# A change to a kernel

A Trainium2 kernel in Tile for eight cores. Each change is traced through the code before it is run; then its result is given, and at the end why.

## The inputs

From the reference program:

~~~python
D_MODEL = 1024
BATCH = 1
SEQ = 512
DEPTH = 2
H_ATTN = 8
D_ATTN = 64
ATTN_QK = H_ATTN * 2 * D_ATTN
ATTN_V = H_ATTN * 2 * D_ATTN
Q_BLOCK = 128
N_BUCKETS = 32
MAX_DISTANCE = 128
H_MLSTM = 4
DK_MLSTM = 128
DV_MLSTM = 256
MLSTM_QK = H_MLSTM * DK_MLSTM
MLSTM_V = H_MLSTM * DV_MLSTM
N_MLSTM_GATES = 4
CONV_WIDTH = 3
MLSTM_CHUNK = 64
D_FF = ((8 * D_MODEL // 3 + 255) // 256) * 256
EPS = 1e-6
SPLIT_SIZES = (ATTN_QK, ATTN_QK, ATTN_V, MLSTM_QK, MLSTM_QK, MLSTM_V, MLSTM_V,
               N_MLSTM_GATES * H_MLSTM, D_MODEL, D_MODEL)
D_IN = 2 * ATTN_QK + ATTN_V + 2 * MLSTM_QK + 2 * MLSTM_V + N_MLSTM_GATES * H_MLSTM + 2 * D_MODEL
kernel_name = 'hybrid_diffattn_mlstm_encoder'
_drawn_inputs = setup_float32
def setup_float32(seed: int = 0) -> dict:
    key = jax.random.key(0)
    ks = jax.random.split(key, 24)
    nrm = jax.random.normal
    D = D_MODEL
    def gain(k, n):
        return 1.0 + 0.05 * nrm(k, (DEPTH, n), jnp.float32)
    ib = 0.1 * nrm(ks[13], (DEPTH, 2, H_MLSTM), jnp.float32)
    fb = jnp.linspace(3.0, 6.0, H_MLSTM, dtype=jnp.float32) + 0.1 * nrm(ks[14], (DEPTH, 2, H_MLSTM), jnp.float32)
    return {
        'x': nrm(ks[0], (BATCH, SEQ, D), jnp.float32),
        'rel_bias': 0.5 * nrm(ks[1], (N_BUCKETS, H_ATTN), jnp.float32),
        'ln_mix_pre': gain(ks[2], D),
        'ln_mix_post': gain(ks[3], D),
        'ln_ffn_pre': gain(ks[4], D),
        'ln_ffn_post': gain(ks[5], D),
        'w_in': nrm(ks[6], (DEPTH, D, D_IN), jnp.float32) * D ** -0.5,
        'lambda_q1': 0.1 * nrm(ks[7], (DEPTH, D_ATTN), jnp.float32),
        'lambda_k1': 0.1 * nrm(ks[8], (DEPTH, D_ATTN), jnp.float32),
        'lambda_q2': 0.1 * nrm(ks[9], (DEPTH, D_ATTN), jnp.float32),
        'lambda_k2': 0.1 * nrm(ks[10], (DEPTH, D_ATTN), jnp.float32),
        'attn_subln': gain(ks[11], 2 * D_ATTN),
        'mlstm_conv': nrm(ks[12], (DEPTH, CONV_WIDTH, 2 * MLSTM_QK), jnp.float32) * CONV_WIDTH ** -0.5,
        'mlstm_gate_bias': jnp.concatenate([ib, fb], axis=1),
        'mlstm_norm': gain(ks[15], MLSTM_V),
        'w_branch_attn': nrm(ks[16], (DEPTH, ATTN_V, D), jnp.float32) * ATTN_V ** -0.5,
        'w_branch_mlstm': nrm(ks[17], (DEPTH, MLSTM_V, D), jnp.float32) * MLSTM_V ** -0.5,
        'w_out': nrm(ks[18], (DEPTH, D, D), jnp.float32) * D ** -0.5,
        'w_gate_up': nrm(ks[19], (DEPTH, D, 2 * D_FF), jnp.float32) * D ** -0.5,
        'w_down': nrm(ks[20], (DEPTH, D_FF, D), jnp.float32) * D_FF ** -0.5,
    }
def setup_float32(seed=0):
    import zlib
    import numpy as np
    out = dict(_drawn_inputs(seed))
    spreads = {}
    factors = {'lambda_q2': 3.392}
    for name, (base, spread) in spreads.items():
        noise = np.random.default_rng([zlib.crc32(name.encode()), seed]).standard_normal(out[name].shape)
        drawn = base * np.exp(spread * noise) if base else spread * noise
        out[name] = __import__('jax').numpy.asarray(drawn.astype(out[name].dtype))
    for name, factor in factors.items():
        out[name] = (out[name] * factor).astype(out[name].dtype)
    return out
def setup_inputs():
    return {k: jnp.asarray(v).astype(jnp.bfloat16) for k, v in setup_float32(0).items()}
~~~

## The kernel

This version passes the check below. Parts that the changes do not touch are left out, as marked.

~~~python
import math
from contextlib import nullcontext
import numpy as np
import ml_dtypes
import concourse.bass as bass
from concourse import mybir
BF = mybir.dt.bfloat16
F32 = mybir.dt.float32
I32 = mybir.dt.int32
ALU = mybir.AluOpType
ACT = mybir.ActivationFunctionType
CORES = ("core_a", "core_b", "hbm")
GROUPS = [list(range(8))]
DEPTH = 2
NH = 2
HT = 256
TOK = 32
# ... lines 18 to 36 left out
def kernel(tc, ins, outs):
# ... lines 38 to 61 left out
    with (
        tc.sbuf_pool(name="const", bufs=1) as cp,
        tc.sbuf_pool(name="wts", bufs=1) as wp,
        tc.sbuf_pool(name="act", bufs=1) as ap_,
# ... lines 66 to 69 left out
    ):
        xr = ap_.tile([64, 1024], BF, name="xr")
        for hf in range(NH):
            nc.sync.dma_start(out=xr[hf * 32 : hf * 32 + 32, :], in_=ins["x"][0, bass.ds(pid_s * TOK + hf * HT, TOK), :])
        LN = ("ln_mix_pre", "ln_mix_post", "ln_ffn_pre", "ln_ffn_post")
# ... lines 75 to 85 left out
        def alloc_in(l):
            w = {}
            for nm in ("aq", "ak", "mq", "mk"):
# ... lines 89 to 103 left out
        def load_qk(l, w, names):
            src = {"aq": win(l, 0), "ak": win(l, 1024), "mq": win(l, 3072, hd), "mk": win(l, 3584, hd)}
            for nm in names:
                nc.sync.dma_start(out=w[nm][:], in_=src[nm])
        def alloc_mix(l, w):
            for nm in ("ga", "gm", "bra", "brm"):
                w[nm] = wp.tile([128, 8, 128], BF, name=f"w_{nm}{l}", tag=f"w_{nm}")
            w["out"] = wp.tile([128, 1024], BF, name=f"w_out{l}", tag="w_out")
        def load_mix(l, w, names):
            src = {
                "ga": win(l, 6160), "gm": win(l, 7184),
# ... lines 115 to 118 left out
            for nm in names:
                nc.sync.dma_start(out=w[nm][:], in_=src[nm])
# ... lines 121 to 129 left out
        def holds(w, names, src):
            for nm in names:
                if nm == "out":
                    spots = [w[nm][0:1, 0:1]]
                else:
                    at = {"tok": (0, 128, 256), "gu": (0, 352)}.get(nm, (0,))
                    spots = [w[nm][0:1, 0, c : c + 1] for c in at]
                    if nm == "dn":
                        spots.append(w[nm][0:1, 2, 0:1])
                for spot in spots:
                    nc.gpsimd.tensor_copy(spot, src)
        W = [alloc_in(0), alloc_in(1) if False else None]
        load_tok(0, W[0])
        for n_, nm in enumerate(LN[1:]):
            nc.scalar.dma_start(out=vecs_r[n_ * 16 : n_ * 16 + 16, :], in_=ins[nm][:, :].rearrange("l (k p) -> (l k) p", p=128))
        nc.scalar.dma_start(out=vecs_r[60:62, :], in_=ins["mlstm_norm"][:, :])
        nc.scalar.dma_start(out=vecs_r[62:64, :], in_=ins["attn_subln"][:, :])
        conv_in = ins["mlstm_conv"].rearrange("l t c -> (l t) c")
        nc.sync.dma_start(out=vecs_r[48:54, :], in_=conv_in[:, bass.ds(hd * 128, 128)])
        nc.sync.dma_start(out=vecs_r[54:60, :], in_=conv_in[:, bass.ds(hd * 128 + 512, 128)])
        gbr = cp.tile([1, DEPTH * 4], BF, name="gbr")
        nc.scalar.dma_start(out=gbr[:], in_=ins["mlstm_gate_bias"][:, :, :].rearrange("l g o -> o (l g)"))
        rb = cp.tile([32, 1], BF, name="rb")
        nc.scalar.dma_start(out=rb[:], in_=ins["rel_bias"][:, :])
        onehot = cp.tile([32, 1024], BF, name="onehot")
        nc.scalar.dma_start(out=onehot[:], in_=c_oh[:, :])
        cf = cp.tile([128, 4, 128], F32, name="cf")
        ident = cf[:, 0, :]
        ones_f = cf[:, 3, :]
        lamr = cp.tile([1, 4, DEPTH * 64], BF, name="lamr")
        for n_, nm in enumerate(("lambda_q1", "lambda_k1", "lambda_q2", "lambda_k2")):
            nc.scalar.dma_start(out=lamr[:, n_, :], in_=ins[nm][:, :].rearrange("(o l) d -> o (l d)", o=1))
        ones_b = cp.tile([128, 128], BF, name="ones_b")
        nc.vector.memset(ones_b[:], 1.0)
        mean_b = cp.tile([128, 128], BF, name="mean_b")
        nc.vector.memset(mean_b[:], 1.0 / 1024)
        one = cp.tile([128, 1], F32, name="one")
        nc.vector.memset(one[:], 1.0)
        onesr = cp.tile([1, 128], F32, name="onesr")
        nc.vector.memset(onesr[:], 1.0)
        epsr = cp.tile([1, TOK], F32, name="epsr")
        nc.vector.memset(epsr[:], EPS)
        xT = [ap_.tile([128, 8, TOK], F32, name=f"xT{hf}") for hf in range(NH)]
        vec0 = cp.tile([128, 16], F32, name="vec0")
        vecs = cp.tile([128, 64], F32, name="vecs")
        def gvec(nm, l):
            n_ = LN.index(nm)
            return vec0[:, l * 8 : l * 8 + 8] if n_ == 0 else vecs[:, (2 * n_ - 2 + l) * 8 : (2 * n_ - 2 + l) * 8 + 8]
        def rsqrt_of(dst, m, n, tag):
            P = dst.shape[0]
            y = wk.tile([P, n], F32, name=f"rs_y{tag}")
            t = wk.tile([P, n], F32, name=f"rs_t{tag}")
            nc.vector.tensor_scalar(y[:].bitcast(I32), m.bitcast(I32), -0.5, float(0x5F370000), op0=ALU.mult, op1=ALU.add)
            nc.vector.scalar_tensor_tensor(t[:], y[:], 0.6155076480504195, y[:], op0=ALU.mult, op1=ALU.mult)
            nc.vector.tensor_tensor(t[:], t[:], m, op=ALU.mult)
            nc.vector.scalar_tensor_tensor(t[:], t[:], -2.0450783982827136, t[:], op0=ALU.add, op1=ALU.mult)
            nc.vector.scalar_tensor_tensor(dst, t[:], 1.8799081414701022, y[:], op0=ALU.add, op1=ALU.mult)
        def rsqrt(dst, src, scale, n, tag):
            m = wk.tile([dst.shape[0], n], F32, name=f"rs_m{tag}")
            nc.vector.tensor_scalar(m[:], src, scale, EPS, op0=ALU.mult, op1=ALU.add)
            rsqrt_of(dst, m[:], n, tag)
        def bc_t(ap2):
            return ap2.unsqueeze(2).to_broadcast([128, 8, TOK])
        def bc_k(ap2):
            return ap2.unsqueeze(1).to_broadcast([128, 8, TOK])
        def normed(src3, g, dst, hook=None):
            sq = wk.tile([128, 8, TOK], BF, name="nsq")
            nc.vector.tensor_tensor(sq[:], src3, src3, op=ALU.mult)
            ps = pav.tile([128, TOK], F32, name="av")
            nc.tensor.matmul(ps[:], onesr[:], epsr[:], start=True, stop=False)
            for k in range(8):
                nc.tensor.matmul(ps[:], mean_b[:], sq[:, k, :], start=False, stop=(k == 7))
            t = wk.tile([128, 8, TOK], F32, name="pn")
            nc.vector.tensor_tensor(t[:], src3, bc_t(g), op=ALU.mult)
            if hook is not None:
                hook()
            r = wk.tile([128, TOK], F32, name="nr")
            rsqrt_of(r[:], ps[:], TOK, "n")
            nc.vector.tensor_tensor(dst, t[:], bc_k(r[:]), op=ALU.mult)
        def post_norm(yT, hf, g, padded=None):
            t = wk.tile([128, 8, TOK], F32, name="pn2")
            normed(yT[:], g, t[:])
            if padded is None:
                nc.vector.tensor_tensor(xT[hf][:], xT[hf][:], t[:], op=ALU.add)
            else:
                z = padded[:]
# ... lines 216 to 224 stand in the diff
                waits = []
                for (d, x), recv in zip(pairs, cc.sems):
                    inc = cc.remote_dma_broadcast_einops(d, x, remote_sem=recv, repeat="R p f -> S p R f")
                    waits.append((cc, recv, inc, d))
            def wait():
# ... lines 230 to 255 stand in the diff
            v0ps = psc.tile([128, 16], BF, name="s")
            xtp = psc.tile([128, 8, 64], BF, name="s")
            for k in range(8):
                nc.tensor.transpose(xtp[:, k, :], xr[:, k * 128 : (k + 1) * 128], IDB[0:64, 0:64])
            nc.tensor.transpose(v0ps[:], vec0_r[:], IDB[0:16, 0:16])
# ... lines 261 to 271 stand in the diff
            rest = ("aq", "ak", "brm", "bra", "ga", "gm", "out", "gu", "dn")
            holds(W[0], rest, cur[1][0:1, 0, 0, 0:1])
            load_qk(0, W[0], ("aq", "ak"))
            nc.sync.dma_start(out=cf[:], in_=c_f[:, :, :])
            fix_gates(W[0])
            vps = psc.tile([128, 64], BF, name="s")
            nc.tensor.transpose(vps[:], vecs_r[:], IDB[0:64, 0:64])
            nc.vector.tensor_copy(vecs[:], vps[:])
        xz = []
        for hf in range(NH):
            t = cp.tile([128, 8, 128], BF, name=f"xz{hf}")
            nc.gpsimd.memset(t[:], 0.0)
            xz.append(t)
        zi = cp.tile([128, 4, 33], F32, name="zi")
        nc.vector.memset(zi[:], 0.0)
        ex = cp.tile([128, 2, 4], F32, name="ex")
        nc.vector.memset(ex[:], 0.0)
        M = cp.tile([33, 512], BF, name="M")
        nc.vector.memset(M[:], 0.0)
        vM = cp.tile([128, 4, 129], BF, name="vM")
        nc.vector.memset(vM[:, :, 128:129], 1.0)
        raws = []
        for nm in ("mqp", "mkp"):
            t = cp.tile([128, 514], BF, name=nm)
            nc.vector.memset(t[:, 0:1], 0.0)
            nc.vector.memset(t[:, 513:514], 0.0)
            raws.append(t)
        def inproj(l):
            w = W[l]
            a = dict(
                qT=ap_.tile([128, 512], BF, name="qT"), kT=ap_.tile([128, 512], BF, name="kT"),
                vA=ap_.tile([128, 4, 128], BF, name="vA"), sgo=ap_.tile([128, 4, 132], F32, name="sgo"),
                G=ap_.tile([128, 4, 4], F32, name="G"),
                tga=ap_.tile([128, 512], BF, name="tga"), tgm=ap_.tile([128, 512], BF, name="tgm"),
            )
            def copy(on_act, dst, src):
                if on_act:
                    nc.scalar.activation(dst, src, ACT.Copy)
                else:
                    nc.vector.tensor_copy(dst, src)
            def proj_steps(nm, hf, ps):
                def step(k):
                    return lambda: nc.tensor.matmul(
                        ps, w[nm][:, k, :], flat(cur[hf])[:, :, k], start=(k == 0), stop=(k == 7)
                    )
                return [step(k) for k in range(8)]
            def projT(nm, hf):
                ps = pp.tile([128, HT], F32, name="pp")[:]
                for step in proj_steps(nm, hf, ps):
                    step()
                return ps
            def tok_steps(b, ps):
                hf, b2 = divmod(b, 2)
                def step(k):
                    def go():
                        lhs = flat(cur[hf])[:, b2 * 128 : b2 * 128 + 128, k]
                        nc.tensor.matmul(ps, lhs, w["tok"][:, k, 0 : ps.shape[1]], start=(k == 0), stop=(k == 7))
                        if k == 0 and hf == 0:
                            nc.tensor.matmul(
                                ps[:, 384:388], ones_b[0:1, :], gbr[:, 4 * l : 4 * l + 4], start=False, stop=False,
                                skip_group_check=True,
                            )
                    return go
                return [step(k) for k in range(8)]
            def tok_evac(b, ps, on_act):
                if b < 2:
                    copy(True, a["G"][:, b, :], ps[:, 384:388])
                nc.scalar.activation(a["sgo"][:, b, 0 : ps.shape[1] - 256], ps[:, 256:], ACT.Tanh, scale=0.5)
                copy(on_act, vM[:, b, 0:128], ps[:, 128:256])
                copy(on_act, a["vA"][:, b, :], ps[:, 0:128])
            def tok(b):
# ... lines 343 to 346 left out
            def raw(n_, hf):
                copy(True, raws[n_][:, 1 + hf * HT : 1 + (hf + 1) * HT], projT(("mq", "mk")[n_], hf))
            def qk_evac(nm, hf, ps, on_act):
                copy(on_act, a["qT" if nm == "aq" else "kT"][:, hf * HT : (hf + 1) * HT], ps)
            def aq(hf):
                qk_evac("aq", hf, projT("aq", hf), True)
            def ak(hf):
                qk_evac("ak", hf, projT("ak", hf), True)
            def gates0():
                ps = pav.tile([128, 2, 4], F32, name="av")
                for b2 in range(2):
                    for k in range(8):
                        lhs = flat(cur[1])[:, b2 * 128 : b2 * 128 + 128, k]
# ... lines 360 to 380 left out
            a["qm"] = ap_.tile([128, 512], BF, name="qm")
            a["km"] = ap_.tile([128, 512], BF, name="km")
            def conv(n_, hf):
# ... lines 384 to 391 left out
                dst = (a["qm"], a["km"])[n_]
                def silu():
                    nc.vector.scalar_tensor_tensor(
                        dst[:, lo:hi], th[:, 0 : hi - lo], 1.0, c[:], op0=ALU.add, op1=ALU.mult
                    )
                return silu
            def gates_out(hf, which):
                sl = slice(hf * HT, (hf + 1) * HT)
                nm, dst = (("ga", a["tga"]), ("gm", a["tgm"]))[which]
                nc.scalar.activation(dst[:, sl], projT(nm, hf), ACT.Tanh, scale=0.5)
# ... lines 402 to 407 left out
            def gates3():
                F = a["F"]
                a_c = ap_.tile([128, 2, 4], F32, name="a_c")
                Fs = ap_.tile([128, 2, 4], F32, name="Fs")
# ... lines 412 to 419 left out
            a.update(gates0=gates0, gates_out=gates_out, gates1=gates1, gates2=gates2, gates3=gates3, conv=conv, projT=projT, tok=tok, raw=raw, aq=aq, ak=ak, log_gates=log_gates)
# ... lines 421 to 434 left out
        with tc.manual_schedule(**ordered):
# ... lines 436 to 457 left out
            load_mix(0, W[0], ("ga", "gm", "brm", "bra", "out"))
            load_ffn(0, W[0])
# ... lines 460 to 463 left out
            A["aq"](0)
            A["ak"](0)
# ... lines 466 to 489 left out
        for l in range(DEPTH):
            w = W[l]
            nxt = l + 1 < DEPTH
# ... lines 493 to 496 left out
            def att_mm(qb, pool, name):
                NMX[qb] = []
                for c in range(2):
# ... lines 500 to 504 left out
                    NMX[qb].append(s)
            def att_max(qb):
                P[qb] = ap_.tile([128, 2, 512], BF, name=f"p{qb}")
# ... lines 508 to 522 left out
            def att_t(qb):
                p, sm = P[qb], SM[qb]
                rr = ap_.tile([128, 2], F32, name=f"rr{qb}")
# ... lines 526 to 552 left out
            aG = [ap_.tile([128, 8, HT], BF, name=f"aG{hf}") for hf in range(NH)]
            def att_piece(hf):
                ors = wk.tile([128, 2], F32, name="ors")
                rsqrt(ors[:], OSS[hf][:], 1.0 / 128, 2, "o")
                tp2 = pp.tile([128, 2, 128], BF, name="pp")
                for b2 in range(2):
                    o, rr = O[hf * 2 + b2]
                    an = wk.tile([128, 128], BF, name="an")
                    nc.vector.tensor_scalar(an[:], o[:], rr[:, 0:1], ors[:, b2 : b2 + 1], op0=ALU.mult, op1=ALU.mult)
                    nc.tensor.transpose(tp2[:, b2, :], an[:], IDB)
                aT = wk.tile([128, HT], BF, name="aT")
                nc.scalar.activation(
                    aT[:], tp2[:].rearrange("p a b -> p (a b)"), ACT.Copy, scale=subln[:, l : l + 1]
                )
                return aG[hf][:], aT[:]
            order = tc.manual_schedule(**ordered)
            order.__enter__()
# ... lines 570 to 576 left out
            S = {}
            for silu in A["silu"]:
                silu()
            for jb in (1, 2, 0, 3):
                pool, name = (pav, "av") if jb == 3 else (psc, "s")
                S[jb] = pool.tile([128, 512], F32, name=name)
            def scores(jb):
                nc.tensor.matmul(S[jb][:], km[:, jb * 128 : (jb + 1) * 128], qm[:], start=True, stop=True)
# ... lines 585 to 587 left out
            fl = ap_.tile([128, 2, 4], F32, name="fl")
            def max_rows(d):
                nc.tensor.matmul(mb[d][:], ones_b[32 * d : 32 * d + 1, :], M[32 * d : 32 * d + 1, :], start=True, stop=True)
            def mask(d, jb):
                nc.tensor.matmul(
                    mb[d][:, jb * 128 : jb * 128 + 128], IDB, maskt[:, d, :], start=False, stop=True, skip_group_check=True
                )
            WT = {}
            def span(d, jb):
                return slice(jb * 128, 512) if d == 0 else slice(0, jb * 128 + 128)
            def weights_exp(d, jb):
                WT[d] = wk.tile([128, 512], F32, name=f"wt{d}")
                full = span(d, jb)
                nc.scalar.activation(WT[d][:, full], mb[d][:, full], ACT.Exp, scale=-1.0, bias=a_c[:, d, jb : jb + 1])
            def weights_mul(d, jb):
                full = span(d, jb)
                wst = ap_.tile([128, 512], BF, name=f"ws{d}{jb}")
                nc.vector.scalar_tensor_tensor(
                    wst[:, full], S[jb][:, full], 0.25 * 128 ** -0.5, WT[d][:, full], op0=ALU.mult, op1=ALU.mult
                )
                ws[d][jb] = wst
            gates_out = A["gates_out"]
            late = pav.tile([128, 512], F32, name="av")
            tok2 = late[:, 0:384]
            qk1 = [late[:, 0:HT], late[:, HT : 2 * HT]]
            fill = A["tok_steps"](2, tok2) + A["tok_steps"](3, spare[:, 0:384])
            fill += A["proj_steps"]("aq", 1, qk1[0]) + A["proj_steps"]("ak", 1, qk1[1])
            fill = iter(fill)
            def filler(n):
                for _ in range(n):
                    next(fill)()
            max_rows(0)
            mask(0, 0)
            filler(6)
            weights_exp(0, 0)
            max_rows(1)
            mask(1, 3)
            scores(0)
            scores(3)
            weights_exp(1, 3)
            weights_mul(0, 0)
            mask(0, 1)
            filler(2)
            scores(1)
            scores(2)
            weights_exp(0, 1)
            A["tok_evac"](2, tok2, False)
            weights_mul(1, 3)
            mask(1, 2)
            filler(4)
            weights_exp(1, 2)
            weights_mul(0, 1)
            mask(0, 2)
            filler(4)
            weights_exp(0, 2)
            weights_mul(1, 2)
            mask(1, 1)
            cps = spare[:, 384:512].bitcast(BF).rearrange("p (b c) -> p b c", b=4)
            for b in range(4):
                nc.tensor.transpose(cps[:, b, 0:33], M[:, b * 128 : (b + 1) * 128], IDB[0:33, 0:33])
            filler(4)
            weights_exp(1, 1)
            weights_mul(0, 2)
            mask(0, 3)
            filler(4)
            weights_exp(0, 3)
            A["tok_evac"](3, spare[:, 0:384], False)
            A["qk_evac"]("aq", 1, qk1[0], True)
            weights_mul(1, 1)
            mask(1, 0)
            filler(8)
            weights_exp(1, 0)
            nc.vector.tensor_tensor(fl[:], cps[:, :, 0:33:32].rearrange("p b d -> p d b"), Fs[:], op=ALU.add)
            weights_mul(0, 3)
# ... lines 662 to 667 stand in the diff
            den2 = wk.tile([128, 4, 2], F32, name="den2")
            AV = [None] * 4
            for ib, pool, name in ((3, pp, "pp"), (0, pav, "av"), (2, pp, "pp"), (1, pav, "av")):
                av = pool.tile([128, 2, 129], F32, name=name)
                isl = slice(ib * 128, ib * 128 + 128)
                for d in range(2):
                    js = list(range(0, ib + 1)) if d == 0 else list(range(3, ib - 1, -1))
                    for n_, jb in enumerate(js):
                        nc.tensor.matmul(
                            av[:, d, :], ws[d][jb][:, isl], vM[:, jb, :], start=(n_ == 0), stop=(n_ == len(js) - 1)
                        )
                AV[ib] = av
            att_mm(0, psc, "s")
            GT = {}
            def gate_mm(nm, hf, pool, name):
                ps = pool.tile([128, HT], F32, name=name)
                for step in A["proj_steps"](nm, hf, ps[:]):
                    step()
                GT[nm, hf] = ps
            def gate_tanh(nm, hf):
                dst = tga if nm == "ga" else tgm
                nc.scalar.activation(dst[:, hf * HT : (hf + 1) * HT], GT[nm, hf][:], ACT.Tanh, scale=0.5)
            gate_mm("ga", 0, pp, "pp")
            gate_mm("gm", 0, pav, "av")
            order4 = (3, 0, 2, 1)
            hts, hus = [None] * 4, [None] * 4
            for pr in (order4[0:2], order4[2:4]):
                dcol = {ib: AV[ib][:, :, 128:129].rearrange("p a b -> p (a b)") for ib in pr}
                for ib in pr:
                    nc.vector.scalar_tensor_tensor(den2[:, ib, :], dcol[ib], -1.0, fl[:, :, ib], op0=ALU.mult, op1=ALU.max)
                for ib in pr:
                    nc.vector.tensor_tensor(den[:, ib, :], den2[:, ib, :], dcol[ib], op=ALU.max)
                for ib in pr:
                    nc.vector.reciprocal(den[:, ib, :], den[:, ib, :])
                for ib in pr:
                    hts[ib] = ap_.tile([128, 128], F32, name=f"ht{ib}")
                    nc.scalar.activation(hts[ib][:], AV[ib][:, 0, 0:128], ACT.Copy, scale=den[:, ib, 0:1])
            for ib in order4:
                hu = ap_.tile([128, 128], F32, name=f"hu{ib}")
                nc.vector.scalar_tensor_tensor(
                    hu[:], AV[ib][:, 1, 0:128], den[:, ib, 1:2], hts[ib][:], op0=ALU.mult, op1=ALU.add
                )
# ... lines 710 to 717 stand in the diff
            att_mm(1, psc, "s")
            gate_mm("ga", 1, pav, "av")
            att_mm(2, pp, "pp")
# ... lines 721 to 736 stand in the diff
            att_t(0)
            att_t(1)
            att_v(0)
            wait_ss()
            pair = wk.tile([128, 1, 4], F32, name="pair")
            nc.vector.scalar_tensor_tensor(
                pair[:], ssG[:, bass.ds(hd_v * 2, 1), :], EPS, ssG[:, bass.ds(hd_v * 2 + 1, 1), :],
                op0=ALU.add, op1=ALU.add,
            )
            hrs = wk.tile([128, 4], F32, name="hrs")
            rsqrt_of(hrs[:], pair[:, 0, :], 4, "h")
            att_v(1)
            mT = wk.tile([128, NH, HT], BF, name="mT")
            hn = wk.tile([128, 4, 128], BF, name="hn")
            def mix_m(hf):
                pm_ = pp.tile([128, HT], F32, name="pp")
                for k in range(8):
                    nc.tensor.matmul(pm_[:], w["brm"][:, k, :], mG[hf][:, k, :], start=(k == 0), stop=(k == 7))
                return pm_
            def mix_a(hf):
                pa_ = pp.tile([128, HT], F32, name="pp")
                for k in range(8):
                    nc.tensor.matmul(pa_[:], w["bra"][:, k, :], aG[hf][:, k, :], start=(k == 0), stop=(k == 7))
                return pa_
            def m_piece(hf):
                tp2 = pp.tile([128, 2, 128], BF, name="pp")
                for b in (hf * 2, hf * 2 + 1):
                    nc.vector.tensor_scalar(hn[:, b, :], hm[:, b, :], hrs[:, b : b + 1], None, op0=ALU.mult)
                    nc.tensor.transpose(tp2[:, b % 2, :], hn[:, b, :], IDB)
                nc.scalar.activation(
                    mT[:, hf, :], tp2[:].rearrange("p a b -> p (a b)"), ACT.Copy, scale=mnorm[:, l : l + 1]
                )
                return mG[hf][:], mT[:, hf, :]
            wait_m0 = send(*m_piece(0))
            warm(4, psc, "s")
            att_max(2)
# ... lines 773 to 779 stand in the diff
            pm_ = mix_m(0)
            att_v(2)
            wait_a0()
            def evac_part(dst, ps, m2, act_only=False):
                if act_only or m2 % 2 == 0:
                    nc.scalar.activation(dst, ps, ACT.Copy, scale=0.5)
                else:
                    nc.vector.tensor_scalar(dst, ps, 0.5, None, op0=ALU.mult)
            def mix_merge(hf, pa_, pm_):
                sl = slice(hf * HT, (hf + 1) * HT)
                t1 = wk.tile([128, HT], F32, name="mg1")
                t2 = wk.tile([128, HT], F32, name="mg2")
                mg = wk.tile([128, HT], BF, name="mg")
                nc.vector.scalar_tensor_tensor(t2[:], tgm[:, sl], 1.0, pm_[:], op0=ALU.add, op1=ALU.mult)
                nc.vector.scalar_tensor_tensor(t1[:], tga[:, sl], 1.0, pa_[:], op0=ALU.add, op1=ALU.mult)
# ... lines 795 to 810 stand in the diff
                act = ACTS[hf]
                for m in ms:
                    n_ = 128 if m < 2 else 96
                    pg = pp.tile([128, HT], F32, name="pp")
                    pu = pp.tile([128, HT], F32, name="pp")
                    for off, ps in ((0, pg), (352, pu)):
                        for k in range(8):
                            nc.tensor.matmul(
                                ps[0:n_, :], w["gu"][:, k, off + m * 128 : off + m * 128 + n_], flat(hG)[:, :, k],
                                start=(k == 0), stop=(k == 7),
                            )
                    th = wk.tile([128, HT], BF, name="ffth")
                    t1 = wk.tile([128, HT], F32, name="fft1")
                    nc.scalar.activation(th[0:n_, :], pg[0:n_, :], ACT.Tanh, scale=0.5)
                    nc.vector.scalar_tensor_tensor(
                        t1[0:n_, :], th[0:n_, :], 1.0, pg[0:n_, :], op0=ALU.add, op1=ALU.mult
                    )
# ... lines 828 to 836 stand in the diff
                        mm = m2 * 2 + m
                        for k in range(3):
                            n_ = 128 if k < 2 else 96
                            nc.tensor.matmul(
# ... lines 841 to 893 stand in the diff
                    for q in range(4):
                        nc.tensor.matmul(
                            ops_[:, c * 128 : c * 128 + 128], xz[hf][:, 2 * q + c, :], IDB, start=(q == 0), stop=(q == 3)
# ... lines 897 to 925 stand in the diff
                A["aq"](0)
                A["ak"](0)
                log_set()
                warm(3)
                g1()
                rest = ("brm", "bra", "out", "gu", "dn")
                holds(W[l + 1], rest, cur[1][0:1, 0, 0, 0:1])
                load_mix(l + 1, W[l + 1], ("brm", "bra", "out"))
# ... lines 934 to 946 stand in the diff
~~~

## The check

Each version is built for the chip and then run in the instruction-level simulator with its race detector on. The run must end, and the outputs must be finite and agree with the reference within bounds. A version can fail by a data race, a semaphore race, a deadlock, NaN or inf, wrong values, a read of memory that it has not written, or a refusal by the build. The simulator fills memory that was never written with NaN and refuses most reads of bytes that still belong to an earlier tile. Tile gives a tile its slot at its first write; tiles of one tag take their slots in the order in which the code first writes them, while other ready work may be reordered; a deadlock over slots is found when the kernel is built.

## Change 1, to the kernel above

~~~diff
--- before.py
+++ after.py
@@ -216,9 +216,9 @@
                 dst = bass.AP(tensor=z.tensor, offset=z.offset, ap=[list(z.ap[0]), [257, 4], [128, 2], [4, TOK]])
                 x4, t4 = (v[:].rearrange("p (q c) t -> p q c t", c=2) for v in (xT[hf], t))
                 nc.vector.tensor_tensor(dst, x4, t4, op=ALU.add)
-        def pre_norm(hf, g):
+        def pre_norm(hf, g, hook=None):
             ho = wk.tile([128, TOK, 8], BF, name="hown")
-            normed(xT[hf][:], g, ho[:].rearrange("p t k -> p k t"))
+            normed(xT[hf][:], g, ho[:].rearrange("p t k -> p k t"), hook)
             return ho
         def gather_start(*pairs, stream=None):
             with tc.collective(replica_groups=GROUPS, shared_outs=[d for d, _ in pairs], sems=len(pairs), stream=stream) as cc:
@@ -230,26 +230,36 @@
                 for cc, recv, inc, d in waits:
                     cc.wait_inc(recv, inc, acquire=[d])
             return wait
-        def gather_h(hf, ho, name):
-            t = ap_.tile([128, 8, TOK, 8], BF, name=name, tag=f"hG{hf}")
-            return t, gather_start((t[:].rearrange("p r t k -> p r (t k)"), ho[:].rearrange("p t k -> p (t k)")))
-        def rs_start(dst, src, hf):
-            with tc.collective(
-                replica_groups=GROUPS, shared_outs=[dst], shared_ins=[src], sems=1, stream=f"rs{hf}"
-            ) as cc:
-                (recv,) = cc.sems
-                inc = cc.remote_dma_broadcast_einops(
+        class Exchange:
+            def __init__(self, outs_, ins_, stream):
+                self.block = tc.collective(
+                    replica_groups=GROUPS, shared_outs=outs_, shared_ins=ins_, sems=len(outs_), stream=stream
+                )
+                self.cc = self.block.__enter__()
+                self.sems = iter(self.cc.sems)
+            def gather(self, dst, src):
+                recv = next(self.sems)
+                inc = self.cc.remote_dma_broadcast_einops(dst, src, remote_sem=recv, repeat="R p f -> S p R f")
+                return lambda: self.cc.wait_inc(recv, inc, acquire=[dst])
+            def reduce(self, dst, src):
+                recv = next(self.sems)
+                inc = self.cc.remote_dma_broadcast_einops(
                     dst, src.rearrange("p m (s t) -> p m s t", s=8), remote_sem=recv,
                     reduce="R p m S t -> S p m t", op=ALU.add,
                 )
-            return lambda: cc.wait_inc(recv, inc, acquire=[dst], acquire_for_writing=[src])
+                return lambda: self.cc.wait_inc(recv, inc, acquire=[dst], acquire_for_writing=[src])
+            def gather_h(self, t, ho):
+                return self.gather(t[:].rearrange("p r t k -> p r (t k)"), ho[:].rearrange("p t k -> p (t k)"))
+            def close(self):
+                self.block.__exit__(None, None, None)
+        def h_tile(name, hf):
+            return ap_.tile([128, 8, TOK, 8], BF, name=f"{name}{hf}", tag=f"{name}{hf}")
         def warm(n, pool=pav, name="av"):
             ps = pool.tile([128, 512], F32, name=name)
             for _ in range(n):
                 nc.tensor.matmul(ps[:], IDB, tbias[:, 0:512], start=True, stop=True)
         def flat(t):
             return t[:].rearrange("p r t k -> p (r t) k")
-        cur = [None, None]
         alloc_mix(0, W[0])
         alloc_ffn(0, W[0])
         with tc.manual_schedule(**ordered):
@@ -261,11 +271,14 @@
             nc.vector.tensor_copy(xT[0][:], xtp[:, :, 0:32])
             nc.vector.tensor_copy(vec0[:], v0ps[:])
             ho = pre_norm(0, gvec("ln_mix_pre", 0))
-            cur[0], wait0 = gather_h(0, ho, "hG0_0")
+            cur = [h_tile("hG", hf) for hf in range(NH)]
+            start = Exchange([t[:].rearrange("p r t k -> p r (t k)") for t in cur], [], None)
+            wait0 = start.gather_h(cur[0], ho)
             nc.vector.tensor_copy(xT[1][:], xtp[:, :, 32:64])
             ho = pre_norm(1, gvec("ln_mix_pre", 0))
+            wait1 = start.gather_h(cur[1], ho)
+            start.close()
             wait0()
-            cur[1], wait1 = gather_h(1, ho, "hG0_1")
             holds(W[0], ("mq", "mk"), cur[0][0:1, 0, 0, 0:1])
             load_qk(0, W[0], ("mq", "mk"))
             wait1()
@@ -662,6 +675,17 @@
             weights_mul(1, 0)
             A["qk_evac"]("ak", 1, qk1[1], True)
             nc.scalar.activation(fl[:], fl[:], ACT.Exp, scale=-1.0)
+            ssG = ap_.tile([128, 8, 4], F32, name="ssG")
+            mG = [ap_.tile([128, 8, HT], BF, name=f"mG{hf}") for hf in range(NH)]
+            hG2 = [h_tile("hH", hf) for hf in range(NH)]
+            part = [ap_.tile([128, 8, HT], BF, name=f"part{hf}") for hf in range(NH)]
+            yT = [ap_.tile([128, 8, TOK], BF, name=f"yT{hf}") for hf in range(NH)]
+            mixes = Exchange(
+                [ssG[:], mG[0][:], aG[0][:], mG[1][:], yT[0][:], aG[1][:], hG2[0][:].rearrange("p r t k -> p r (t k)"), yT[1][:],
+                 hG2[1][:].rearrange("p r t k -> p r (t k)")],
+                [part[0][:], part[1][:]], "m",
+            )
+            send = mixes.gather
             hm = ap_.tile([128, 4, 128], BF, name="hm")
             hss = ap_.tile([128, 4], F32, name="hss")
             den = wk.tile([128, 4, 2], F32, name="den")
@@ -710,8 +734,7 @@
                 hj = wk.tile([128, 128], BF, name="oj")
                 nc.scalar.activation(hj[:], hu[:], ACT.Square, scale=1.0 / 16, accum_out=hss[:, ib : ib + 1])
                 hus[ib] = hu
-            ssG = ap_.tile([128, 8, 4], F32, name="ssG")
-            wait_ss = gather_start((ssG[:], hss[:]))
+            wait_ss = send(ssG[:], hss[:])
             gate_tanh("ga", 0)
             att_max(0)
             gate_tanh("gm", 0)
@@ -721,16 +744,6 @@
             gate_mm("gm", 1, psc, "s")
             for ib in range(4):
                 nc.vector.scalar_tensor_tensor(hm[:, ib, :], sgo[:, ib, 0:128], 1.0, hus[ib][:], op0=ALU.add, op1=ALU.mult)
-            mG = [ap_.tile([128, 8, HT], BF, name=f"mG{hf}") for hf in range(NH)]
-            exchange = tc.collective(
-                replica_groups=GROUPS, shared_outs=[mG[0][:], aG[0][:], mG[1][:]], sems=3, stream="m"
-            )
-            cc = exchange.__enter__()
-            recvs = iter(cc.sems)
-            def send(dst, src):
-                recv = next(recvs)
-                inc = cc.remote_dma_broadcast_einops(dst, src, remote_sem=recv, repeat="R p f -> S p R f")
-                return lambda: cc.wait_inc(recv, inc, acquire=[dst])
             att_max(1)
             gate_tanh("ga", 1)
             gate_tanh("gm", 1)
@@ -773,7 +786,6 @@
             wait_a0 = send(*att_piece(0))
             att_mm(3, psc, "s")
             wait_m1 = send(*m_piece(1))
-            exchange.__exit__(None, None, None)
             att_t(2)
             att_max(3)
             wait_m0()
@@ -795,16 +807,14 @@
                 nc.vector.tensor_tensor(mg[:], t1[:], t2[:], op=ALU.add)
                 return mg
             def mix_out(hf, mg):
-                part = ap_.tile([128, 8, HT], BF, name=f"part{hf}")
                 for m2 in range(4):
                     ps = pp.tile([128, 2, HT], F32, name="pp")
                     for m in range(2):
                         mm = m2 * 2 + m
                         nc.tensor.matmul(ps[:, m, :], w["out"][:, mm * 128 : (mm + 1) * 128], mg[:], start=True, stop=True)
-                    evac_part(part[:, m2 * 2 : m2 * 2 + 2, :], ps[:], m2)
-                yT = ap_.tile([128, 8, TOK], BF, name=f"yT{hf}")
-                return yT, rs_start(yT[:], part[:], hf)
-            ACTS, PART = {}, {}
+                    evac_part(part[hf][:, m2 * 2 : m2 * 2 + 2, :], ps[:], m2, hf == 1)
+                return mixes.reduce(yT[hf][:], part[hf][:])
+            ACTS = {}
             def ffn_up(hf, hG, ms):
                 if 0 in ms:
                     ACTS[hf] = wk.tile([128, 3, HT], BF, name="ffact")
@@ -828,9 +838,6 @@
                     nc.vector.tensor_tensor(act[0:n_, m, :], t1[0:n_, :], pu[0:n_, :], op=ALU.mult)
             def ffn_down(hf, ms):
                 act = ACTS[hf]
-                if 0 in ms:
-                    PART[hf] = ap_.tile([128, 8, HT], BF, name=f"part{hf}")
-                part = PART[hf]
                 for m2 in ms:
                     ps = pp.tile([128, 2, HT], F32, name="pp")
                     for m in range(2):
@@ -841,53 +848,58 @@
                                 ps[:, m, :], w["dn"][0:n_, k, mm * 128 : (mm + 1) * 128], act[0:n_, k, :],
                                 start=(k == 0), stop=(k == 2),
                             )
-                    evac_part(part[:, m2 * 2 : m2 * 2 + 2, :], ps[:], m2, hf == 1)
+                    evac_part(part[hf][:, m2 * 2 : m2 * 2 + 2, :], ps[:], m2, hf == 1)
                 if 3 in ms:
-                    yT = ap_.tile([128, 8, TOK], BF, name=f"yT{hf}")
-                    return yT, rs_start(yT[:], part[:], hf)
-            hG2 = [None, None]
+                    return ffns.reduce(yT[hf][:], part[hf][:])
             pa_ = mix_a(0)
             att_t(3)
             mg = mix_merge(0, pa_, pm_)
             att_v(3)
-            y0, w0 = mix_out(0, mg)
-            wait_a1 = gather_start(att_piece(1), stream="m")
+            w0 = mix_out(0, mg)
+            wait_a1 = send(*att_piece(1))
             wait_m1()
             pm_ = mix_m(1)
+            warm(6)
+            w0()
+            post_norm(yT[0], 0, gvec("ln_mix_post", l))
             wait_a1()
-            w0()
-            y1, w1 = mix_out(1, mix_merge(1, mix_a(1), pm_))
-            post_norm(y0, 0, gvec("ln_mix_post", l))
-            warm(5)
-            ho = pre_norm(0, gvec("ln_ffn_pre", l))
-            warm(5)
-            hG2[0], g0 = gather_h(0, ho, f"hG2_{l}0")
+            pa_ = mix_a(1)
+            mgs = []
+            ho = pre_norm(0, gvec("ln_ffn_pre", l), lambda: mgs.append(mix_merge(1, pa_, pm_)))
+            g0 = mixes.gather_h(hG2[0], ho)
+            w1 = mix_out(1, mgs[0])
+            g0()
             w1()
-            g0()
             if nxt:
                 W[l + 1] = alloc_in(l + 1)
                 holds(W[l + 1], ("g16", "tok"), hG2[0][0:1, 0, 0, 0:1])
                 load_tok(l + 1, W[l + 1])
-            post_norm(y1, 1, gvec("ln_mix_post", l))
-            warm(4)
+            ffn_up(0, hG2[0], (0,))
+            post_norm(yT[1], 1, gvec("ln_mix_post", l))
             ho = pre_norm(1, gvec("ln_ffn_pre", l))
-            hG2[1], g1 = gather_h(1, ho, f"hG2_{l}1")
-            ffn_up(0, hG2[0], (0, 1, 2))
+            g1 = mixes.gather_h(hG2[1], ho)
+            mixes.close()
+            ffn_up(0, hG2[0], (1, 2))
             g1()
+            hN = [h_tile("hG" if nxt else "oG", hf) for hf in range(NH)]
+            ffns = Exchange(
+                [t for hf in range(NH) for t in (yT[hf][:], hN[hf][:].rearrange("p r t k -> p r (t k)"))],
+                [part[0][:], part[1][:]], "f",
+            )
             if nxt:
                 holds(W[l + 1], ("mq",), hG2[1][0:1, 0, 0, 0:1])
                 load_qk(l + 1, W[l + 1], ("mq",))
-            y0, w0 = ffn_down(0, (0, 1, 2, 3))
+            w0 = ffn_down(0, (0, 1, 2, 3))
             ffn_up(1, hG2[1], (0, 1, 2))
             w0()
             if nxt:
                 fix_gates(W[l + 1])
                 alloc_mix(l + 1, W[l + 1])
                 alloc_ffn(l + 1, W[l + 1])
-                holds(W[l + 1], ("mk", "aq", "ak", "ga", "gm"), y0[0:1, 0, 0:1])
+                holds(W[l + 1], ("mk", "aq", "ak", "ga", "gm"), yT[0][0:1, 0, 0:1])
                 load_qk(l + 1, W[l + 1], ("mk", "aq", "ak"))
                 load_mix(l + 1, W[l + 1], ("ga", "gm"))
-            post_norm(y0, 0, gvec("ln_ffn_post", l), None if nxt else xz[0])
+            post_norm(yT[0], 0, gvec("ln_ffn_post", l), None if nxt else xz[0])
             def last(hf):
                 ops_ = psc.tile([128, 256], F32, name="s")
                 for c in range(2):
@@ -897,29 +909,31 @@
                         )
                 oo = wk.tile([128, 256], BF, name="oo")
                 nc.vector.tensor_copy(oo[:], ops_[:])
-                oG = ap_.tile([128, 8, 256], BF, name=f"oG{hf}")
-                return oG, gather_start((oG[:], oo[:]))
+                oG = hN[hf][:].rearrange("p r t k -> p r (t k)")
+                return oG, ffns.gather(oG, oo[:])
             def store(hf, oG):
                 nc.sync.dma_start(
                     out=out[0, hf * HT : (hf + 1) * HT, :].rearrange("(r t) (q f) -> (t q) r f", t=TOK, q=4),
-                    in_=oG[:],
+                    in_=oG,
                 )
             ffn_down(1, (0, 1))
             if nxt:
                 ho = pre_norm(0, gvec("ln_mix_pre", l + 1))
             if nxt:
-                cur[0], g0 = gather_h(0, ho, f"hG0_{l + 1}0")
-                y1, w1 = ffn_down(1, (2, 3))
+                cur = hN
+                g0 = ffns.gather_h(cur[0], ho)
+                w1 = ffn_down(1, (2, 3))
                 g0()
                 w1()
                 A = inproj(l + 1)
                 warm(9)
                 A["tok"](0)
-                post_norm(y1, 1, gvec("ln_ffn_post", l))
+                post_norm(yT[1], 1, gvec("ln_ffn_post", l))
                 A["tok"](1)
                 A["raw"](0, 0)
                 ho = pre_norm(1, gvec("ln_mix_pre", l + 1))
-                cur[1], g1 = gather_h(1, ho, f"hG0_{l + 1}1")
+                g1 = ffns.gather_h(cur[1], ho)
+                ffns.close()
                 A["raw"](1, 0)
                 A["conv"](0, 0)()
                 A["conv"](1, 0)()
@@ -934,13 +948,14 @@
                 load_ffn(l + 1, W[l + 1])
                 second_half()
             else:
-                y1, w1 = ffn_down(1, (2, 3))
+                w1 = ffn_down(1, (2, 3))
                 oG0, g0 = last(0)
                 w1()
                 g0()
                 store(0, oG0)
-                post_norm(y1, 1, gvec("ln_ffn_post", l), xz[1])
+                post_norm(yT[1], 1, gvec("ln_ffn_post", l), xz[1])
                 oG1, g1 = last(1)
+                ffns.close()
                 g1()
                 store(1, oG1)
             order.__exit__(None, None, None)
~~~

### Trace

1. The diff in order.
   - `pre_norm` gains `hook`.
   - `gather_h` and `rs_start` give way to `Exchange`, which enters one `tc.collective` and hands out one semaphore per transfer. `h_tile` names tags.
   - `start` covers both first gathers.
   - `mixes` opens before the mLSTM averages with nine outputs and `[part[0], part[1]]` as `shared_ins`. The old `exchange` block goes.
   - `mix_out` and `ffn_down` write preallocated `part[hf]`.
   - The tail of the mix is reordered.
   - `ffns` has four outputs and the same two parts.
   - The output gather lands in `hN`, tag `oG0` or `oG1`.

2. Does the semaphore count fit the calls? `sems=len(outs_)` gives 2, 9 and 4. `start` makes two gathers. `mixes` serves `ssG`, `m_piece(0)`, `att_piece(0)`, `m_piece(1)`, `mix_out(0)`, `att_piece(1)`, `hG2[0]`, `mix_out(1)`, `hG2[1]`: nine. `ffns` serves `yT[0]`, `cur[0]`, `yT[1]`, `cur[1]` when `nxt`, and `yT[0]`, `yT[1]`, `oG0`, `oG1` otherwise: four each. The order is identical on all cores, so `next(self.sems)` neither runs out nor pairs different transfers.

3. Shapes. `h_tile` is `[128, 8, 32, 8]` BF, 4096 bytes per partition. Viewed as `p r (t k)` it is `[128, 8, 256]`, the shape of the old `oG`. `oo` is `[128, 256]`, and `repeat="R p f -> S p R f"` fits. `store` passes `in_=oG`, already an AP. `part[hf]` is `[128, 8, 256]`; splitting 256 by `s=8` leaves t=32, and the sum over R has the shape of `yT[hf]`. Legal.

4. Is a gather buffer offered while old readers remain? `mixes` opens while `cur` still feeds `gate_mm`, but `hG2` now has tag `hH`, so the two no longer share bytes. This adds 2 × 4096 = 8192 bytes per partition; the full total rests on left-out lines. `aG`, made at the loop head, was last read in layer 0 by `mix_a`, long before layer 1. `hN` of tag `hG` opens after `g1()`, when the last projection from the old `cur` has been issued; entry can order itself behind those readers. `hH` in layer 1 follows all `ffn_up` calls of layer 0.

5. Does `ffns` offer `yT` too early? Both `post_norm(yT[0], ...)` and `post_norm(yT[1], ...)` with `ln_mix_post` precede it in the schedule. `w0()` and `w1()` from `mixes` have been waited. The next reads, `w0(); ... post_norm(yT[0])` (when `nxt`, with the `holds` on `yT[0]` before it, also behind `w0()`) and `w1(); ... post_norm(yT[1])`, come after the new reductions. Closed by those waits.

6. The hook: `normed` calls it after `t` is computed and before `rsqrt_of`. It runs `mix_merge(1, pa_, pm_)`, which writes `mg1`, `mg2`, `mg`; none is `nsq`, `pn`, `nr` or `rs_*`. `mgs[0]` is filled before `mix_out(1, mgs[0])`. `pa_` and `pm_` are two `pp` tiles, as many as the old call held. `wait_a1()` precedes `mix_a(1)` and `wait_m1()` precedes `mix_m(1)`. No stale gather is read.

7. Python scope: `cur` is bound in the first schedule block and rebound by `cur = hN`; `inproj` calls `flat(cur[hf])` later and finds the new list. `ffns` is bound before the first `ffn_down`. Waits after `close()` also occurred before, since `gather_start` returned its `wait` out of its `with`.

8. The reductions. Who reads `part`? A gather names its source nowhere in the collective, and its wait is `acquire=[dst]`. A reduction names `shared_ins` and waits with `acquire_for_writing=[src]` on the receive semaphore. A local DMA reading a local source would need neither. The pair makes sense if each core S collects its slice from the `part` of every R, so that the increments from all cores mean both that `dst` is complete and that nobody reads `src` any longer.

9. What then tells a reader that a peer's `part` is filled? In the old code `mix_out` evacuated four pairs of blocks into `part` and only then called `rs_start`, whose `with tc.collective(... shared_ins=[src] ...)` was entered after the last `evac_part`. Entry, with its ready signals to peers, came after the data. In the new code `Exchange.__init__` runs `self.block.__enter__()` with `part` before `hm` is even allocated; the first `evac_part(part[hf]...)` comes only after `att_v(3)` and `mix_merge(0, pa_, pm_)`. `reduce` makes only the one remote DMA call.

10. Could a later transfer carry the order? Take `part[0]` in layer 0. Between its last evacuation and the reduce nothing is awaited from a peer. Earlier exchanges of `mixes` awaited are `wait_ss`, `wait_m0`, `wait_a0`; each peer sent those before it filled `part[0]`. Core S may therefore issue its reduction when its own copy is ready while peer R is still in `evac_part`. The local dependency covers only S's own bytes.

11. The second use repeats it. `ffns` opens with `part` holding mix results that `w0()` and `w1()` released for writing. `ffn_down(0, (0, 1, 2, 3))` then overwrites `part[0]`, with no handshake visible between the last evacuation on R and the reduction on S. The eighth block, `m2=3`, is the one a faster peer would meet unfinished.

12. What could still close it? If the reduction call itself exchanges a readiness signal per transfer, the order is restored. Its implementation is not among the printed lines, and the Trainium skill does not say how this call signals; it states only, on the DMA page, that the completion semaphore is the order a DMA's author has. The printed code moves the one visible signal ahead of the writes.

13. Weighing. Counts, shapes, tags, output buffers and waits close. The open place is `part`: its collective now opens before the writes, in both exchanges and both layers. If readiness is given on entry, a peer's read and the local `evac_part` are unordered on every schedule. Timing alone might leave the values right, or leave unwritten bytes in layer 0, but a race detector would meet the missing order. The forecast is a data race on `part`, with real doubt because the call's own handshake is unseen.

Verdict before the run: it fails with a data race (chance of passing: 45 in 100).

### Result

The version failed with a data race.

~~~text
concourse.bass_interp.WorkerRaceCondition: Worker process crashed during simulation: 1 (exit code 1), 2 (exit code 1), 3 (exit code 1), 5 (exit code 1), 6 (exit code 1), 7 (exit code 1), 8 (exit code 1)
Worker 1 raised bass_rust.RaceCondition: Multi-core race on part0_638: prior op issued by core 0, current op issued by core 6 (detected on core 0)
READ(part0_638) without proper synchronization with prior op WRITE(part0_638) which is core 0 Activation instruction #86, but this READ is only synchronized with core 0 Activation instructions through #78.
Prior Instruction I-985 : ACT Activation wait:S[PE_88]>=323 out=[dt.bfloat16@part0_638_set:[[2048, 128], [1, 512]]] in=[dt.float32@pp_982_set:[[512, 128], [1, 512]], 0, 0.5, 0] func=ActivationFunctionType.Copy  update:S[Activation_88]++1 layer=timed_kernel
Current Instruction I-998 :  PL RemoteDMABroadcastHostgenTriggerAnt wait:S[Activation_88]>=71 out=[dt.bfloat16@yT0_640_set:[[256, 128], [1, 256]]] in=[dt.bfloat16@part0_638_set:[[2048, 128], [1, 2048]]] contiguous_bytes=64 remote_sem=107 remote_sem_name=collective_6_88 local_sem_update=SyncUpdate(sync_type='semaphore', id=110, ant_name='DMAHOSTGEN0_88', update_mode='sem-add-imm', update_value=16, update_reg=None) src_stride_d=64 src_stride_i=262144 src_stride_j=512 dst_stride_s=0 dst_stride_i=262144 dst_stride_j=64 dim_i=128 dim_j=8 dst_shared=False cce=1 cce_dtype=6 replica_group_size=8 port_ [cut]
Prior Instruction Traceback:
File "kernel.py", line 858, in kernel
w0 = mix_out(0, mg)
File "kernel.py", line 815, in mix_out
evac_part(part[hf][:, m2 * 2 : m2 * 2 + 2, :], ps[:], m2, hf == 1)
File "kernel.py", line 797, in evac_part
nc.scalar.activation(dst, ps, ACT.Copy, scale=0.5)
~~~

## Trying a fix

Steps 9 to 11 found it. Core 6's pull for `yT0` reads core 0's `part0_638`, while core 0's Activation write #86 is outside what is ordered, #78. The hoisted entry is at fault for both parts, in `mixes` and `ffns`; each reduction needs an entry after its evacuations.

~~~diff
--- before.py
+++ after.py
@@ -681,9 +681,10 @@
             part = [ap_.tile([128, 8, HT], BF, name=f"part{hf}") for hf in range(NH)]
             yT = [ap_.tile([128, 8, TOK], BF, name=f"yT{hf}") for hf in range(NH)]
-            mixes = Exchange(
-                [ssG[:], mG[0][:], aG[0][:], mG[1][:], yT[0][:], aG[1][:], hG2[0][:].rearrange("p r t k -> p r (t k)"), yT[1][:],
-                 hG2[1][:].rearrange("p r t k -> p r (t k)")],
-                [part[0][:], part[1][:]], "m",
-            )
+            mixes = Exchange([ssG[:], mG[0][:], aG[0][:], mG[1][:]], [], "m")
+            def wide(t):
+                return t[:].rearrange("p r t k -> p r (t k)")
+            def reduced(hf, outs_):
+                link = Exchange([yT[hf][:]] + outs_, [part[hf][:]], f"rs{hf}")
+                return link, link.reduce(yT[hf][:], part[hf][:])
             send = mixes.gather
             hm = ap_.tile([128, 4, 128], BF, name="hm")
@@ -787,4 +788,5 @@
             att_mm(3, psc, "s")
             wait_m1 = send(*m_piece(1))
+            mixes.close()
             att_t(2)
             att_max(3)
@@ -807,5 +809,5 @@
                 nc.vector.tensor_tensor(mg[:], t1[:], t2[:], op=ALU.add)
                 return mg
-            def mix_out(hf, mg):
+            def mix_out(hf, mg, outs_):
                 for m2 in range(4):
                     ps = pp.tile([128, 2, HT], F32, name="pp")
@@ -814,5 +816,5 @@
                         nc.tensor.matmul(ps[:, m, :], w["out"][:, mm * 128 : (mm + 1) * 128], mg[:], start=True, stop=True)
                     evac_part(part[hf][:, m2 * 2 : m2 * 2 + 2, :], ps[:], m2, hf == 1)
-                return mixes.reduce(yT[hf][:], part[hf][:])
+                return reduced(hf, outs_)
             ACTS = {}
             def ffn_up(hf, hG, ms):
@@ -837,5 +839,5 @@
                     )
                     nc.vector.tensor_tensor(act[0:n_, m, :], t1[0:n_, :], pu[0:n_, :], op=ALU.mult)
-            def ffn_down(hf, ms):
+            def ffn_down(hf, ms, outs_=None):
                 act = ACTS[hf]
                 for m2 in ms:
@@ -851,11 +853,11 @@
                     evac_part(part[hf][:, m2 * 2 : m2 * 2 + 2, :], ps[:], m2, hf == 1)
                 if 3 in ms:
-                    return ffns.reduce(yT[hf][:], part[hf][:])
+                    return reduced(hf, outs_)
             pa_ = mix_a(0)
             att_t(3)
             mg = mix_merge(0, pa_, pm_)
             att_v(3)
-            w0 = mix_out(0, mg)
-            wait_a1 = send(*att_piece(1))
+            mixes, w0 = mix_out(0, mg, [aG[1][:], wide(hG2[0])])
+            wait_a1 = mixes.gather(*att_piece(1))
             wait_m1()
             pm_ = mix_m(1)
@@ -868,5 +870,6 @@
             ho = pre_norm(0, gvec("ln_ffn_pre", l), lambda: mgs.append(mix_merge(1, pa_, pm_)))
             g0 = mixes.gather_h(hG2[0], ho)
-            w1 = mix_out(1, mgs[0])
+            mixes.close()
+            mixes, w1 = mix_out(1, mgs[0], [wide(hG2[1])])
             g0()
             w1()
@@ -883,12 +886,8 @@
             g1()
             hN = [h_tile("hG" if nxt else "oG", hf) for hf in range(NH)]
-            ffns = Exchange(
-                [t for hf in range(NH) for t in (yT[hf][:], hN[hf][:].rearrange("p r t k -> p r (t k)"))],
-                [part[0][:], part[1][:]], "f",
-            )
             if nxt:
                 holds(W[l + 1], ("mq",), hG2[1][0:1, 0, 0, 0:1])
                 load_qk(l + 1, W[l + 1], ("mq",))
-            w0 = ffn_down(0, (0, 1, 2, 3))
+            ffns, w0 = ffn_down(0, (0, 1, 2, 3), [wide(hN[0])] if nxt else [])
             ffn_up(1, hG2[1], (0, 1, 2))
             w0()
@@ -923,5 +922,6 @@
                 cur = hN
                 g0 = ffns.gather_h(cur[0], ho)
-                w1 = ffn_down(1, (2, 3))
+                ffns.close()
+                ffns, w1 = ffn_down(1, (2, 3), [wide(hN[1])])
                 g0()
                 w1()
@@ -949,5 +949,6 @@
                 second_half()
             else:
-                w1 = ffn_down(1, (2, 3))
+                ffns.close()
+                ffns, w1 = ffn_down(1, (2, 3), [wide(t) for t in hN])
                 oG0, g0 = last(0)
                 w1()
~~~

Every entry that offers `part[hf]` now follows its last `evac_part`, so its ready signals cover the data. Blocks never nest, and the counts are 4, 3, 2, then 2 and 2, or 1 and 3 in the last layer. The risks are semaphore reuse between blocks of one stream and a second race in the reordered tail. Each reused slot has its earlier count awaited first, so a pass is likely. Chance of passing: 77 in 100.

The patched version passed the check.

The run confirms that entering each reduction's block after its evacuations orders the peers' reads; the patched version was not run on a chip. The patch cures the fault. It gives up the single early entry for each exchange, and only the first four gathers of `mixes` keep theirs: a layer now enters five blocks after `start`, where the change had two. The `ffns` hunks were not tested alone. "Each reused slot has its earlier count awaited first" guesses at how a stream assigns semaphores, which is not printed.

## Why change 1 failed

The deciding rule is that a broadcast with `reduce=` is a read: each receiver pulls its slice from all eight sources, and its own dependency on `part` covers only its own copy. Before the change, `rs_start` entered `with tc.collective(... shared_ins=[src] ...)` after the last `evac_part`, so that entry carried the order.

On a chip this would do harm too: the message shows no order between two cores, the Trainium skill's architecture page calls unsynchronised access to one memory a real hazard, and a faster core would sum unfinished partial results.

The trace in hindsight. Steps 9 and 10 decided it, and they hold.

Step 8 is false in "the increments from all cores mean both that `dst` is complete": the remote count, 64, counts peers' reads of this core's source.

Step 11 is false in "is the one a faster peer would meet unfinished": `m2=3` writes the seventh and eighth blocks, the fourth of four pairs, and nothing printed orders the other three pairs before a peer's read either. In the reported mix, an Activation write with `hf` 0 comes from `m2` 0 or 2.

Step 12 rested on the unprinted remote call; the result settles it: no handshake there covered the write. Step 11's second site, `ffns`, was not shown failing by a run; the patched version moves its entries too.

To carry over. When several transfers are merged under one collective entered early, check for each `reduce=` transfer that the entry naming its source in `shared_ins` still comes after the last write of that source, or that each pull is held for some other signal that every peer sends after its own last write, because peers read it.
